# A change to a kernel

A Trainium2 kernel in Tile for eight cores. Each change is traced through the code before it is run; then its result is given, and at the end why.

## The inputs

From the reference program:

~~~python
D_MODEL = 1024
BATCH = 1
SEQ = 2048
DEPTH = 1
EPS = 1e-6
GRID_W = 64
D_MIX = D_MODEL
GLA_HEADS = 4
GLA_DK = 64
GLA_DV = 128
GLA_KEY_WIDTH = GLA_HEADS * GLA_DK
GLA_WIDTH = GLA_HEADS * GLA_DV
GLA_GATE_RANK = 16
GLA_GATE_NORM = 16.0
GLA_CHUNK = 64
ATT_HEADS = 8
ATT_KV_HEADS = 2
ATT_HEAD_DIM = 64
ATT_WIDTH = ATT_HEADS * ATT_HEAD_DIM
ATT_KV_WIDTH = ATT_KV_HEADS * ATT_HEAD_DIM
Q_BLOCK = 128
ROPE_THETA = 10000.0
N_GROUPS = 8
EXPERTS_PER_GROUP = 8
N_EXPERTS = N_GROUPS * EXPERTS_PER_GROUP
TOP_K = 2
D_EXPERT = 512
MOE_BLOCK = 128
IN_SIZES = (GLA_KEY_WIDTH, GLA_KEY_WIDTH, GLA_WIDTH, GLA_WIDTH,
            GLA_GATE_RANK, GLA_GATE_RANK,
            ATT_WIDTH, ATT_KV_WIDTH, ATT_KV_WIDTH)
D_IN = 2336
kernel_name = "hymba_gla_axialgqa_hmoe_encoder"
_drawn_inputs = setup_float32
def setup_float32(seed: int = 0) -> dict:
    key = jax.random.key(0)
    ks = jax.random.split(key, 24)
    f32 = jnp.float32
    L = DEPTH
    def nrm(k, shape, scale):
        return jax.random.normal(k, shape, f32) * scale
    def gain(k, shape):
        return 1.0 + 0.02 * jax.random.normal(k, shape, f32)
    return {
        "x": nrm(ks[0], (BATCH, SEQ, D_MODEL), 1.0),
        "norm1_gain": gain(ks[1], (L, D_MODEL)),
        "w_in": nrm(ks[2], (L, D_MODEL, D_IN), D_MODEL ** -0.5),
        "gla_up_fwd": nrm(ks[3], (L, GLA_GATE_RANK, GLA_KEY_WIDTH), GLA_GATE_RANK ** -0.5),
        "gla_up_fwd_bias": nrm(ks[4], (L, GLA_KEY_WIDTH), 0.1),
        "gla_up_bwd": nrm(ks[5], (L, GLA_GATE_RANK, GLA_KEY_WIDTH), GLA_GATE_RANK ** -0.5),
        "gla_up_bwd_bias": nrm(ks[6], (L, GLA_KEY_WIDTH), 0.1),
        "gla_out_gain": gain(ks[7], (L, GLA_DV)),
        "q_norm_gain": gain(ks[8], (L, ATT_HEAD_DIM)),
        "k_norm_gain": gain(ks[9], (L, ATT_HEAD_DIM)),
        "att_out_gain": gain(ks[10], (L, ATT_WIDTH)),
        "w_out": nrm(ks[11], (L, D_MIX, D_MODEL), D_MIX ** -0.5),
        "norm2_gain": gain(ks[12], (L, D_MODEL)),
        "w_group": nrm(ks[13], (L, D_MODEL, N_GROUPS), D_MODEL ** -0.5),
        "b_group": nrm(ks[14], (L, N_GROUPS), 0.01),
        "w_expert": nrm(ks[15], (L, D_MODEL, N_EXPERTS), D_MODEL ** -0.5),
        "b_expert": nrm(ks[16], (L, N_EXPERTS), 0.01),
        "w_gate": nrm(ks[17], (L, N_EXPERTS, D_MODEL, D_EXPERT), D_MODEL ** -0.5),
        "w_up": nrm(ks[18], (L, N_EXPERTS, D_MODEL, D_EXPERT), D_MODEL ** -0.5),
        "w_down": nrm(ks[19], (L, N_EXPERTS, D_EXPERT, D_MODEL), D_EXPERT ** -0.5),
        "final_gain": gain(ks[20], (D_MODEL,)),
    }
def setup_float32(seed=0):
    import zlib
    import numpy as np
    out = dict(_drawn_inputs(seed))
    spreads = {}
    factors = {'gla_up_fwd_bias': 3.561,
     'gla_up_bwd_bias': 3.391,
     'gla_out_gain': 4.837,
     'q_norm_gain': 3.353,
     'k_norm_gain': 3.331,
     'att_out_gain': 3.208,
     'norm2_gain': 3.112,
     'b_group': 5.544,
     'b_expert': 5.631,
     'final_gain': 2.943}
    for name, (base, spread) in spreads.items():
        noise = np.random.default_rng([zlib.crc32(name.encode()), seed]).standard_normal(out[name].shape)
        drawn = base * np.exp(spread * noise) if base else spread * noise
        out[name] = __import__('jax').numpy.asarray(drawn.astype(out[name].dtype))
    for name, factor in factors.items():
        out[name] = (out[name] * factor).astype(out[name].dtype)
    return out
def setup_inputs():
    return {k: jnp.asarray(v).astype(jnp.bfloat16) for k, v in setup_float32(0).items()}
~~~

## The kernel

This version passes the check below. Parts that the changes do not touch are left out, as marked.

~~~python
import numpy as np
import concourse.bass as bass
import concourse.tile as tile
from concourse import mybir
from concourse.libnrt import PhysicalAddress, get_dma_mask_from_physical, logical_to_physical_core_id
from contextlib import ExitStack
F32 = mybir.dt.float32
F16 = mybir.dt.float16
BF = mybir.dt.bfloat16
I32 = mybir.dt.int32
U32 = mybir.dt.uint32
AF = mybir.ActivationFunctionType
ALU = mybir.AluOpType
AX = mybir.AxisListType
G8 = [list(range(8))]
# ... lines 16 to 22 left out
def _tables():
    T = 2048
# ... lines 25 to 35 left out
    ct = np.zeros((8, 128, 80), np.float32)
# ... lines 37 to 50 left out
    ct = ct.reshape(8 * 128, 80)
# ... lines 52 to 69 left out
def front(tc, ins, es, pp, tap):
    nc = tc.nc
    V, S, Gp, PE = nc.vector, nc.scalar, nc.gpsimd, nc.tensor
    R = {}
# ... lines 74 to 84 left out
    S.dma_start(out=g1b[:], in_=ins["norm1_gain"][0:1, :].broadcast_to([128, 1024]))
    cst = base.tile([128, 1184], F32, name="cst")
    S.dma_start(out=cst[:], in_=cst_d[:, :])
    R["cst"] = cst
    idf = cst[:, 0:128]
    idb = base.tile([128, 128], BF, name="idb")
# ... lines 91 to 100 left out
        S.activation(out, ss, AF.Ln, bias=epst[:], scale=1.0 / n)
        S.activation(out, out, AF.Exp, scale=-0.5)
# ... lines 103 to 109 left out
    ct = base.tile([128, 80], F32, name="ct")
    S.dma_start(out=ct[:], in_=ct_d[bass.ds(pid * 128, 128), :])
    R["ct"] = ct
    rtb = base.tile([128, 2, 2, 64], F32, name="rtb")
    S.dma_start(out=rtb[:].rearrange("p a b c -> p (a b c)"), in_=rt_d[bass.ds(pid * 128, 128), :])
    qg = base.tile([128, 64], BF, name="qg")
    kg = base.tile([128, 64], BF, name="kg")
    S.dma_start(out=qg[:], in_=ins["q_norm_gain"][0:1, :].broadcast_to([128, 64]))
    S.dma_start(out=kg[:], in_=ins["k_norm_gain"][0:1, :].broadcast_to([128, 64]))
# ... lines 119 to 198 left out
    with tc.collective(replica_groups=G8, shared_outs=[KV[:]], sems=1) as cc:
        cc.remote_dma_broadcast_einops(KV[:], send[:], remote_sem=cc.sems[0], repeat="R p f -> S p R f")
        cc.wait_inc(cc.sems[0], 16, acquire=[KV[:]])
    QA = pB.tile([128, 8, 256], F16, name="QA")
    QB = pB.tile([128, 8, 256], F16, name="QB")
    for t in range(2):
# ... lines 205 to 213 left out
        tp = pp.tile([128, 8, 128], F16, name="tpq", tag="T", bufs=2)
# ... lines 215 to 217 left out
        tp = pp.tile([128, 8, 128], F16, name="tpq", tag="T", bufs=2)
        for h in range(8):
            PE.transpose(tp[:, h], qhh[:, h].rearrange("p a d -> p (a d)"), idh[:])
        S.copy(QB[:, :, ts_], tp[:])
    QD = KD = zs = upf = bif = gt = blast = qs = ks = qd = kl = E1 = dec = Vg = klN = klNv = KVc = gsend = Am = G2 = s16 = fl = ogb = None
# ... lines 223 to 243 left out
        S.dma_start(out=upb[0:16, :, 0:64], in_=ins["gla_up_fwd"][0].rearrange("r (h d) -> r h d", h=4))
        S.dma_start(out=upb[16:32, :, 64:128], in_=ins["gla_up_bwd"][0].rearrange("r (h d) -> r h d", h=4))
        V.tensor_copy(upf[:], upb[:])
        bi = pG.tile([128, 4], BF, name="bi")
        S.dma_start(out=bi[0:64, :], in_=ins["gla_up_fwd_bias"][0].rearrange("(h d) -> d h", h=4))
        S.dma_start(out=bi[64:128, :], in_=ins["gla_up_bwd_bias"][0].rearrange("(h d) -> d h", h=4))
        bif = pG.tile([128, 4], F32, name="bif")
        V.tensor_copy(bif[:], bi[:])
    def gla_b():
        nonlocal gt, blast, qs, ks, qd, kl, E1, dec, s16, fl
# ... lines 254 to 274 left out
        fl = lambda a: a.rearrange("p h t -> p (h t)")
        rmf = rm[:].rearrange("p a b -> p (a b)")
        V.tensor_tensor_scan(fl(bb[0:64]), rmf[0:64], fl(la[0:64]), 0.0, ALU.mult, ALU.add)
        V.tensor_tensor_scan(fl(bb[64:128])[:, ::-1], rmf[64:128, ::-1], fl(la[64:128])[:, ::-1], 0.0, ALU.mult, ALU.add)
# ... lines 279 to 283 left out
        for lo, ir, il in ((0, 31, 63), (64, 32, 0)):
            sl = slice(lo, lo + 64)
            V.tensor_tensor(d14[sl], b4[sl], b4[sl, :, ir:ir + 1].broadcast_to([64, 16, 64]), ALU.subtract)
            V.tensor_tensor(d34[sl], b4[sl, :, il:il + 1].broadcast_to([64, 16, 64]), b4[sl], ALU.subtract)
            V.tensor_copy(blast[sl], b4[sl, :, il])
# ... lines 289 to 298 left out
        Gp.tensor_tensor(qd[:], QD[:], E2[:], ALU.mult)
        dec = pB.tile([128, 4, 4], F32, name="dec")
        S.activation(dec[:].rearrange("p h n -> p (h n)"), blast[:], AF.Exp, scale=s16)
    def gla_c():
        nonlocal Vg
        Vg = pB.tile([128, 2, 512], F32, name="Vg")
        for t in range(2):
            ps = pp.tile([128, 512], F32, name="ps_gv", tag="G", bufs=1)
            proj_nat(ps[:], t, 512, 512)
            S.copy(Vg[:, t], ps[:])
# ... lines 309 to 319 left out
    def gla_d():
        nonlocal KVc, gsend
        KVc = pB.tile([128, 4, 4, 128], F32, name="KVc")
        for t in range(2):
            for c in range(2):
# ... lines 325 to 328 left out
                if c == 0:
                    S.copy(KVc[:, t * 2 + c], ps[:])
# ... lines 331 to 336 left out
        V.tensor_reduce(gsend[:, 512:516], bl4, AX.X, ALU.add)
        for eng, lo, order in ((V, 0, (0, 1, 2, 3)), (Gp, 64, (3, 2, 1, 0))):
            sl = slice(lo, lo + 64)
            prev = KVc[sl, order[0]]
            for n in order[1:]:
                eng.tensor_tensor(gs[sl], prev, bc(dec[sl, :, n], 2, 128), ALU.mult)
                eng.tensor_tensor(gs[sl], gs[sl], KVc[sl, n], ALU.add)
                prev = gs[sl]
    def gla_e():
        nonlocal Am
        Am = []
        mk = pB.tile([128, 2, 128], I32, name="mk")
        V.tensor_copy(mk[:], cst[:, 128:384].rearrange("p (a c) -> p a c", a=2))
        Ab = gt["g1"][:].rearrange("p h t -> p (h t)")[:, 0:512].rearrange("p (h c) -> p h c", h=4)
        Gp.memset(Ab, 0.0)
        for t in range(2):
            A2 = pB.tile([128, 4, 128], F32, name=f"A{t}")
            Gp.memset(A2[:], 0.0)
            ts_ = slice(t * 128, (t + 1) * 128)
# ... lines 356 to 363 left out
    def gla_f():
        nonlocal G2, ogb
        ogb = pB.tile([128, 128], BF, name="ogb")
        S.dma_start(out=ogb[:], in_=ins["gla_out_gain"][0:1, :].broadcast_to([128, 128]))
        G2 = pB.tile([128, 2, 512], F32, name="G2")
        for t in range(2):
# ... lines 370 to 378 left out
            Gp.tensor_tensor(G2[:, t].rearrange("p (h e) -> p h e", h=4), den[:].rearrange("p (h e) -> p h e", h=4),
                             bc(ogb[:], 1, 4), ALU.mult)
            yield
    pH = pX = GST = st = None
    def exchange():
        nonlocal pH, pX, GST, st
# ... lines 385 to 388 left out
        pX = tc.alloc_tile_pool(name="gstx", bufs=1, side="right")
        R["pools"], R["pH"] = (pT, pB), pH
        R["pp"] = pp
        GST = pX.tile([128, 8, 516], F32, name="GST")
        with tc.collective(replica_groups=G8, shared_outs=[GST[:]], sems=1) as cc:
            cc.remote_dma_broadcast_einops(GST[:], gsend[:], remote_sem=cc.sems[0], repeat="R p f -> S p R f")
            cc.wait_inc(cc.sems[0], 16, acquire=[GST[:]])
        st = [pH.tile([128, 4, 128], F32, name=f"st{n}") for n in range(4)]
    aob = pB.tile([128, 512], BF, name="aob")
    S.dma_start(out=aob[:], in_=ins["att_out_gain"][0:1, :].broadcast_to([128, 512]))
    R["xs"] = xs
    mT = [base.tile([128, 2, 8, 128], BF, name=f"mT{t}") for t in range(2)]
    att_rs = [base.tile([128, 1], F32, name=f"att_rs{t}") for t in range(2)]
    att_ss = [base.tile([128, 4], F32, name=f"att_ss{t}") for t in range(2)]
    R["mT"], R["att_rs"] = mT, att_rs
    def kA(v, half, q2, ab, rows=slice(0, 128)):
        j = half * 4 + q2 * 2
        return KV[rows, j:j + 2, v * 512 + ab * 256:v * 512 + ab * 256 + 256]
    nms, Oalls = {}, {}
    Sx, Px, Tx, Cx = {}, {}, {}, {}
    def st_S(u):
        t, hp, half, hh = u
        ts_ = slice(t * 128, (t + 1) * 128)
# ... lines 412 to 416 left out
        for q2 in range(2):
            rows = slice(q2 * 64, q2 * 64 + 64)
            PE.matmul(S_[:, q2 * 512:(q2 + 1) * 512], QB[rows, hp * 2 + hh, ts_], kA(v, half, q2, 1, rows),
# ... lines 420 to 424 left out
        V.tensor_reduce(nm[:, hh, half:half + 1], S_[:], AX.X, ALU.max, negate=True)
        Pt = Px[u] = pT.tile([128, 1024], F16, name="Pt", bufs=3)
        S.activation(Pt[:], S_[:], AF.Exp, bias=nm[:, hh, half:half + 1])
    def st_T(u, i):
        Pt = Px.pop(u)
        tp = pp.tile([128, 8, 128], F16, name="tpp", tag="T", bufs=2)
        for k in range(8):
            PE.transpose(tp[:, k], Pt[:, k * 128:(k + 1) * 128], idh[:])
        PT = Cx[u] = pT.tile([128, 8, 128], F16, name="PT", bufs=3)
        (S.copy if i % 4 == 3 else V.tensor_copy)(PT[:], tp[:])
    def st_P(u, i):
        t, hp, half, hh = u
        v = hp // 2
        PT = Cx.pop(u)
# ... lines 439 to 443 left out
        S.copy(Oalls[t, hp][:, hh, half], Ot[:])
    def att_pair(t, hp):
# ... lines 446 to 467 left out
        if hp == 3:
            tot = pT.tile([128, 1], F32, name="ao_tot")
            V.tensor_reduce(tot[:], att_ss[t][:], AX.X, ALU.add)
            rsq(att_rs[t][:], tot[:], 512)
    wops = {}
    def w_op_a(t, src, k0, nk):
        hl_ = wops[t, k0] = pT.tile([128, 2, nk * 128], BF, name=f"wop{nk}")
        S.copy(hl_[:, 0], src)
        V.tensor_tensor(hl_[:, 1], src, hl_[:, 0], ALU.subtract)
    def w_op_b(t, k0, nk):
        hl_ = wops.pop((t, k0))
        tp = pp.tile([128, 2, nk, 128], BF, name="tpw", tag="T", bufs=2)
        for hl in range(2):
            for k in range(nk):
                PE.transpose(tp[:, hl, k], hl_[:, hl, k * 128:(k + 1) * 128], idb[:])
        V.tensor_copy(mT[t][:, :, k0:k0 + nk], tp[:])
    def gla_states():
        Lj = GST[:, :, 512:516].rearrange("p j h -> p h j")
        Wl = pX.tile([128, 4, 8, 8], F32, name="Wl")
        Ws = pX.tile([128, 4, 8], F32, name="Ws")
        Bt = ct[:, 0:64]
        for h in range(4):
            Gp.tensor_tensor(Wl[:, h], Bt.rearrange("p (j i) -> p j i", j=8), bc(Lj[:, h], 1, 8), ALU.mult)
        V.tensor_reduce(Ws[:], Wl[:], AX.X, ALU.add)
        S.activation(Ws[:], Ws[:], AF.Exp, scale=s16)
        V.tensor_tensor(Ws[:], Ws[:], bc(ct[:, 64:72], 1, 4), ALU.mult)
        Sin = pX.tile([128, 4, 128], F32, name="Sin")
# ... lines 495 to 501 left out
        for eng, lo, order in ((Gp, 64, (3, 2, 1, 0)), (V, 0, (0, 1, 2, 3))):
            sl = slice(lo, lo + 64)
            S.copy(st[order[0]][sl], Sin[sl])
            for a, b in zip(order[:-1], order[1:]):
                src = (Sin if a == order[0] else st[a])[sl]
                eng.tensor_tensor(st[b][sl], src, bc(dec[sl, :, a], 2, 128), ALU.mult)
                eng.tensor_tensor(st[b][sl], st[b][sl], KVc[sl, a], ALU.add)
    def gla_out(t):
# ... lines 510 to 519 left out
        S.copy(og[:], psf)
        S.activation(sq[:], psf, AF.Square)
        ss = pT.tile([128, 4], F32, name="ogss")
        V.tensor_reduce(ss[:], sq[:].rearrange("p (h e) -> p h e", h=4), AX.X, ALU.add)
        rs = pT.tile([128, 4], F32, name="ogrs")
        rsq(rs[:], ss[:], 128)
        Gp.tensor_tensor(sq[:], og[:], G2[:, t], ALU.mult)
        Gp.tensor_tensor(G2[:, t].rearrange("p (h e) -> p h e", h=4), sq[:].rearrange("p (h e) -> p h e", h=4),
                         bc(rs[:], 2, 128), ALU.mult)
    def filler():
# ... lines 530 to 539 left out
        pX.release()
        R["pR1b"] = tc.alloc_tile_pool(name="ring1b", bufs=1, side="right")
        R["load"](None, 4)
# ... lines 543 to 563 left out
        R["cc"].remote_dma_broadcast_einops(R["infs"][0][:], R["info"][0][:], remote_sem=R["cc"].sems[1],
                                            repeat="R p f -> S p R f")
# ... lines 566 to 571 left out
    late = []
    with tc.manual_schedule(engines={mybir.EngineType.PE}):
        st_S(units[0])
        st_S(units[1])
        for i, u in enumerate(units):
# ... lines 577 to 581 left out
            while late and late[0][0] <= i:
                late.pop(0)[1]()
# ... lines 584 to 586 left out
            if half == 1 and hh == 1:
                att_pair(t, hp)
                late.append((i + 3, lambda t=t, hp=hp: w_op_b(t, 4 + hp, 1)))
        for _ in fill:
            pass
        for _, f in late:
            f()
    return R
def weight_ring(tc, ins, R):
    nc = tc.nc
    V, S, Gp = nc.vector, nc.scalar, nc.gpsimd
    base = R["base"]
    pR = R["pR"] = tc.alloc_tile_pool(name="ring", bufs=1, side="right")
    pL = R["pL"] = tc.alloc_tile_pool(name="tail", bufs=1, side="right")
    N1, N2 = R["ring"] = RING
# ... lines 602 to 609 left out
    R["h_all"] = nc.dram_tensor("h_all", [2, 1024, 1024], BF)
    R["info"] = [pL.tile([128, 8], F32, name=f"info{t}") for t in range(2)]
    for t in range(2):
        Gp.memset(R["info"][t][:], 0.0)
    R["infs"] = [base.tile([128, 8, 8], F32, name=f"infs{t}") for t in range(2)]
# ... lines 615 to 619 left out
    def load(late, upto, after=None):
        while R["wnext"] < upto:
            m = R["wnext"]
            slot = (m + 2) % (N1 + 2 + N2)
            if slot >= N1 and "pR1b" not in R or slot >= N1 + 2 and late is None:
                return
            pool, tag, n = (pR, "w1", N1) if slot < N1 else (R["pR1b"], "w1b", 2) if slot < N1 + 2 else (late, "w2", N2)
            e, kind = m // 3, m % 3
            src = ins[("w_gate", "w_up", "w_down")[kind]][0, bass.ds(pid * 8 + e, 1)]
# ... lines 629 to 632 left out
            if after is not None:
                Gp.tensor_copy(t[:, 0, 0:1], after)
            d = nc.sync.dma_start(out=t[:], in_=src.rearrange("o (k p) c -> p (o k) c", p=128))
            if after is not None:
# ... lines 637 to 643 left out
    def landing(late):
# ... lines 645 to 647 left out
        pool, tag, n = (pR, "w1", N1) if slot < N1 else (R["pR1b"], "w1b", 2) if slot < N1 + 2 else (late, "w2", N2)
        return pool.tile([128, 4, 1024], BF, name="land", tag=tag, bufs=n)
    R["landing"] = landing
    def weights(e, late):
        load(late, 3 * e + 3)
        return [R["wt"][3 * e + j] for j in range(3)]
    R["weights"], R["load"] = weights, load
    def start(after):
        for j in range(2):
            Gp.tensor_copy(wout[j][:, 0, 0:1], after)
# ... lines 658 to 664 left out
        Gp.tensor_copy(g2T[:], g2b[:])
        nc.sync.dma_start(out=fgb[:], in_=ins["final_gain"][:].unsqueeze(0).broadcast_to([128, 1024]))
        Gp.tensor_tensor(wrf[:], wr[:], bc(g2T[:], 2, 72), ALU.mult)
        Gp.tensor_copy(wr2[:, 0], wrf[:])
        Gp.tensor_tensor(wr2[:, 1], wrf[:], wr2[:, 0], ALU.subtract)
        load(None, N1 - 2)
    R["start"] = start
def tail_h(tc, R, pp, tap, t):
    nc = tc.nc
    V, S, Gp, PE = nc.vector, nc.scalar, nc.gpsimd, nc.tensor
    pL, mT, wout, xs = R["pL"], R["mT"][t], R["wout"], R["xs"]
    h = R["h"] = pL.tile([128, 1024], F32, name="h")
    for part in range(2):
        ps = pp.tile([128, 1024], F32, name="ps_h", tag="S", bufs=2)
        for i in range(8):
            k, hl = part * 4 + i // 2, i % 2
            for n in range(2):
                PE.matmul(ps[:, n * 512:(n + 1) * 512], mT[:, hl, k], wout[part][:, k % 4, n * 512:(n + 1) * 512],
# ... lines 683 to 691 left out
    for n in range(2):
        c = slice(n * 512, n * 512 + 512)
        V.scalar_tensor_tensor(h[:, c], ps[:, c], R["att_rs"][t][:], h[:, c], ALU.mult, ALU.add)
        S.copy(hb[:, 0, c], h[:, c])
    for n in range(2):
        c = slice(n * 512, n * 512 + 512)
        V.tensor_tensor(hb[:, 1, c], h[:, c], hb[:, 0, c], ALU.subtract)
    hd = R["h_all"][t]
    if t == 0:
        R["ccm"] = tc.collective(replica_groups=G8, shared_outs=[hd, R["infs"][0][:]], sems=2)
        cc = R["cc"] = R["ccm"].__enter__()
        cc.remote_dma_broadcast_einops(hd, hb[:, 0], remote_sem=cc.sems[0], repeat="R p f -> S (R p) f")
    yield
def tail_route(tc, R, pp, tap, t, hook=None):
    nc = tc.nc
    V, S, Gp, PE = nc.vector, nc.scalar, nc.gpsimd, nc.tensor
    pL, h, hb, idb, info, oh64, brow = R["pL"], R["h"], R["hb"], R["idb"], R["info"], R["oh64"], R["brow"]
    IOT = R["cst"][:, 640:1152]
# ... lines 710 to 716 left out
    for hl in range(2):
        tp = pp.tile([128, 8, 128], BF, name="tpm", tag="T", bufs=2)
        for k in range(8):
            PE.transpose(tp[:, k], hb[:, hl, k * 128:(k + 1) * 128], idb[:])
        (V.tensor_copy if hl == 0 else S.copy)(hT[:, hl], tp[:])
        yield
    pl = pp.tile([128, 72], F32, name="ps_lg", tag="G", bufs=1)
    for j, (a, b) in enumerate(((0, 0), (0, 1), (1, 0))):
# ... lines 725 to 738 left out
    V.tensor_scalar(oh[:], IOT[:, 0:8], inf(0), None, ALU.is_equal)
# ... lines 740 to 743 left out
    V.tensor_reduce(el[:], sel[:].rearrange("p (g e) -> p e g", g=8), AX.X, ALU.add)
# ... lines 745 to 757 left out
    for j in (1, 2):
        eid = sm("eid", 1)
        V.tensor_scalar(eid[:], inf(0), 8.0, inf(j), ALU.mult, ALU.add)
        if t == 0 and j == 1:
            V.tensor_scalar(oh64[:], IOT[:, 0:64], eid[:], None, ALU.is_equal)
        else:
            V.scalar_tensor_tensor(oh64[:], IOT[:, 0:64], eid[:], oh64[:], ALU.is_equal, ALU.add)
def stage2(tc, ins, outs, R, pp, tap, late):
    nc = tc.nc
    V, S, Gp, PE = nc.vector, nc.scalar, nc.gpsimd, nc.tensor
    cst, ct, idb, idh, rsq, fgb = R["cst"], R["ct"], R["idb"], R["idh"], R["rsq"], R["fgb"]
    info, oh64, h_all, g2T = R["info"], R["oh64"], R["h_all"], R["g2T"]
    U, ONE, IOT, TOK = cst[:, 384:512], cst[:, 512:640], cst[:, 640:1152], cst[:, 1152:1168]
    PB = dict(tag="S", bufs=2)
    PT_ = dict(tag="T", bufs=2)
    PO = dict(tag="O", bufs=1)
    p2 = tc.alloc_tile_pool(name="moe", bufs=1)
    pX = tc.alloc_tile_pool(name="xg", bufs=3)
    p3 = tc.alloc_tile_pool(name="rt", bufs=1)
    iota16 = p2.tile([128, 384], F16, name="iota16")
    V.tensor_copy(iota16[:], IOT[:, 0:384])
    UB = p2.tile([128, 2, 128], BF, name="UB")
    V.tensor_copy(UB[:].rearrange("p a b -> p (a b)"), cst[:, 384:640])
    UH, ONH = UB[:, 0], UB[:, 1]
    UM = p2.tile([128, 128], BF, name="UM")
    V.tensor_tensor(UM[:], U, ONE, ALU.subtract)
    infs = R["infs"]
    R["cc"].wait_inc(R["cc"].sems[0], 16, acquire=[h_all[0]])
    R["cc"].wait_inc(R["cc"].sems[1], 16, acquire=[infs[0][:]])
    R["ccm"].__exit__(None, None, None)
    vals = p3.tile([128, 16, 12], F16, name="vals")
    V.memset(vals[:, :, 10:12], 1.0)
    V.tensor_copy(vals[:, :, 0], cst[:, 1168:1184])
    V.tensor_copy(vals[:, :, 1], TOK)
    O1 = p3.tile([128, 16, 384], F16, name="O1")
# ... lines 793 to 796 left out
    def place(t):
        c = slice(t * 8, t * 8 + 8)
        V.tensor_scalar(mem[:, c], infs[t][:, :, 0], ct[:, 72:73], None, ALU.is_equal)
        V.tensor_tensor_scan(cum[:, 0:t * 8 + 8], ONH[:, 0:t * 8 + 8], mem[:, 0:t * 8 + 8], 0.0, ALU.mult, ALU.add)
        pq = pp.tile([128, 8], F32, name="ps_pos", **PO)
        PE.matmul(pq[:], UM[:], mem[:, c], start=True, stop=False)
        PE.matmul(pq[:], ONH, cum[:, c], start=False, stop=True)
        ia = infs[t]
# ... lines 805 to 807 left out
    def onehots(t):
        c = slice(t * 8, t * 8 + 8)
        ia = infs[t]
# ... lines 811 to 813 left out
        for i in range(t * 8, t * 8 + 8):
            V.tensor_scalar(O1[:, i], iota16[:], -1.0e4, gp[:, i:i + 1], ALU.add, ALU.is_equal)
# ... lines 816 to 818 left out
        for i in range(t * 8, t * 8 + 8):
            for s in range(3):
                PE.matmul(psl[0][:, s], O1[:, i, s * 128:(s + 1) * 128], vals[:, i], start=i == 0 and s == 0,
                          stop=i == 15 and s == 2, skip_group_check=True)
    def early():
        onehots(0)
    mset = tc.manual_schedule(engines={mybir.EngineType.PE, mybir.EngineType.DVE, mybir.EngineType.Pool})
    mset.__enter__()
    with tc.collective(replica_groups=G8, shared_outs=[h_all[1], infs[1][:]], sems=2) as cc:
        th = tail_h(tc, R, pp, tap, 1)
        next(th)
# ... lines 830 to 836 stand in the diff
        cc.remote_dma_broadcast_einops(h_all[1], R["hb"][:, 0], remote_sem=cc.sems[0], repeat="R p f -> S (R p) f")
# ... lines 838 to 844 stand in the diff
    psl = psl[0]
    sl = p2.tile([128, 3, 12], F32, name="sl")
    sv = p2.tile([128, 3, 4], F16, name="sv")
    S.copy(sv[:, :, 0:2], psl[:, :, 0:2])
    S.copy(sv[:, :, 2:4], psl[:, :, 8:10])
    I8 = bc(IOT[:, 1:9], 1, 3)
    Ma = p3.tile([128, 3, 8], F32, name="Ma")
    Mb = p3.tile([128, 3, 8], F32, name="Mb")
    Mm = p3.tile([128, 3, 8], BF, name="Mm")
    V.tensor_tensor(Ma[:], I8, bc(psl[:, :, 2], 2, 8), ALU.is_equal)
    V.tensor_tensor(Mb[:], I8, bc(psl[:, :, 3], 2, 8), ALU.is_equal)
    V.tensor_tensor(Mm[:], Ma[:], Mb[:], ALU.add)
    pq = pp.tile([128, 3, 8], F32, name="ps_pos2", **PO)
# ... lines 858 to 860 left out
    q2 = p2.tile([128, 3, 8], F32, name="q2")
    V.tensor_copy(sl[:], psl[:])
    V.scalar_tensor_tensor(q2[:], Mm[:], -1.0e4, pq[:], ALU.mult, ALU.add)
    O2 = p2.tile([128, 8, 3, 128], F16, name="O2")
    O2T = p2.tile([128, 8, 3, 128], F16, name="O2T")
    eidx = p2.tile([128, 8], I32, name="eidx")
    ers = p2.tile([128, 8], F32, name="ers")
    X = {}
    rows = h_all[:].rearrange("t r f -> (t r) f")
    def expert_rows(es, **kw):
        e0, n = es[0], len(es)
        pe = pp.tile([128, n, 4], F32, name="ps_er", **kw)
        for e in es:
            for s in range(3):
                V.tensor_scalar(O2[:, e, s], iota16[:, 0:128], -1.0e4, q2[:, s, e:e + 1], ALU.add, ALU.is_equal)
            for s in range(3):
                PE.matmul(pe[:, e - e0], O2[:, e, s], sv[:, s], start=s == 0, stop=s == 2)
        ec = slice(e0, e0 + n)
# ... lines 879 to 886 stand in the diff
    hidx = p2.tile([128, 3], I32, name="hidx")
    V.tensor_copy(hidx[:], sl[:, :, 0])
    oi = p2.tile([128, 36], I32, name="oi")
    oif = p3.tile([128, 3], F32, name="oif")
# ... lines 891 to 897 stand in the diff
    V.tensor_tensor(oif[:], oif[:], sl[:, :, 1], ALU.add)
    V.tensor_copy(oi[:, 0:3], oif[:])
# ... lines 900 to 911 stand in the diff
    gte = p2.tile([128, 3, 8], F32, name="gte")
    V.tensor_tensor(gte[:], Ma[:], bc(gat[:, :, 0], 2, 8), ALU.mult)
    V.tensor_tensor(Mb[:], Mb[:], bc(gat[:, :, 1], 2, 8), ALU.mult)
    V.tensor_tensor(gte[:], gte[:], Mb[:], ALU.add)
    mset.__exit__(None, None, None)
    p3.release()
    pp.release()
    pp = R["pp"] = tc.alloc_tile_pool(name="pp3", bufs=1, space=bass.MemoryType.PSUM)
    PB, PT_, PO = dict(tag="S", bufs=3), dict(tag="T", bufs=1), dict(tag="O", bufs=1)
    p4 = tc.alloc_tile_pool(name="ex", bufs=2)
    Y = p4.tile([128, 8, 1024], BF, name="Y", bufs=1)
# ... lines 923 to 929 stand in the diff
            PE.transpose(px[:, k], xs_[:, k * 128:(k + 1) * 128], idh[:])
        V.tensor_tensor(xT[:], px[:], bc(g2T[:], 2, 128), ALU.mult)
    st_ = {}
    cn = p2.tile([128, 64], F32, name="cn")
    gc = p2.tile([128, 4, 8], F32, name="gc")
    fl = p2.tile([128, 8], F32, name="fl")
    fli = p2.tile([128, 1], I32, name="fli")
    Rot = p2.tile([128, 128], F16, name="Rot")
    RotB = p2.tile([128, 128], BF, name="RotB")
# ... lines 939 to 973 stand in the diff
            Gp.tensor_scalar(O2g[:, s], O2[:, e, s], gte[:, s, e:e + 1], None, ALU.mult)
        tp = pp.tile([128, 3, 128], F32, name="tpo", **PT_)
        for s in range(3):
            PE.matmul(tp[:, s], O2g[:, s], (idh if s < 2 else Rot)[:], start=True, stop=True)
        S.copy(O2T[:, e], tp[:])
    def gate_up(e, j):
        if j == 0:
            st_[e] = (R["weights"](e, late), pp.tile([128, 2, 4, 128], F32, name="ps_gu", **PB),
                      p4.tile([128, 4, 128], F32, name="sg"), p4.tile([128, 4, 128], BF, name="hT"))
        ws, pgu, sg, hT = st_[e]
        xT = xTs[e]
        for f in range(4):
            for k in range(8):
                PE.matmul(pgu[:, j, f], ws[j][:, k, f * 128:(f + 1) * 128], xT[:, k], start=k == 0, stop=k == 7)
        if j == 0:
            S.activation(sg[:], pgu[:, 0], AF.Silu)
        else:
            V.tensor_tensor(hT[:], sg[:], pgu[:, 1], ALU.mult)
    def down(e):
        ws, pgu, sg, hT = st_.pop(e)
        wd = ws[2]
        py = pp.tile([128, 1024], F32, name="ps_y", **PB)
        for n in range(2):
# ... lines 997 to 1016 stand in the diff
                spare = R["landing"](late)
# ... lines 1018 to 1028 stand in the diff
    with nc.allow_low_precision(reason="row numbers below 2^24"):
        tc.keep_in_program_order(V.tensor_reduce(im[:, 8:9], o2a[:, :, 1], AX.X, ALU.add))
    tc.keep_in_program_order(V.tensor_copy(im[:, 0:8], o2a[:, :, 0]))
    V.tensor_scalar(im[:], im[:], -1, None, ALU.add)
    def scatter(src, idx):
        i = Gp.indirect_dma_start(out=out2, out_offset=bass.IndirectOffsetOnAxis(ap=idx, axis=0),
                                  in_=src, in_offset=None, bounds_check=2047, oob_is_err=False).ins
        tc.declare_no_dep(i, group="scatter", reason="every scatter writes rows of its own")
# ... lines 1037 to 1043 stand in the diff
            rs = p4.tile([128, 1], F32, name="zrs")
# ... lines 1045 to 1054 stand in the diff
                    S.activation(zq[:, c], pz[:, c], AF.Square, accum_out=ss[:, n:n + 1])
            V.tensor_tensor(zf, (z if s < 2 else pz)[:], fgb[:], ALU.mult)
            V.tensor_tensor(ss[:, 2:3], ss[:, 0:1], ss[:, 1:2], ALU.add)
            rsq(rs[:], ss[:, 2:3], 1024)
            V.tensor_scalar(zo, zf, rs[:], None, ALU.mult)
            for arm in tc.SwitchCoreId([mybir.EngineType.Pool], n=128):
                rank = arm.logical % 8
                first = logical_to_physical_core_id(arm.logical - rank, arm.node_id_4)
                if rank:
                    to = PhysicalAddress.from_phys(first)
                    cc.remote_dma(land[s][rank // 4][:, rank % 4, :], land[s][0][:, 0, :], remote_sem=cc.sems[s], pid=to.pnc,
                                  routing_id=to.rid, dma_engine_mask=get_dma_mask_from_physical(int(arm) % 128, first))
                else:
                    if s == 0:
                        scatter(land[s][0][:, 0, :], oia[:, 0, s:s + 1])
                        cc.wait_entry_barrier(synchronizes=[])
                    inc = 0
                    for r in range(1, 8):
                        peer = logical_to_physical_core_id(arm.logical + r, arm.node_id_4)
                        inc += bin(get_dma_mask_from_physical(peer, first)).count("1")
                    cc.wait_inc(cc.sems[s], inc, acquire=[l[:] for l in land[s]])
                    if s < 2:
# ... lines 1077 to 1085 stand in the diff
    late.release()
    flag = nc.values_load(fli[0:1, 0:1], min_val=0, max_val=3)
    with tc.If(flag > 0):
        for r in range(8):
            Gp.indirect_dma_start(out=out2, out_offset=bass.IndirectOffsetOnAxis(ap=im[:, r:r + 1], axis=0),
                                  in_=land[2][r // 4][:, r % 4, :], in_offset=None, bounds_check=2047, oob_is_err=False)
        with tc.If(flag > 1):
            dense(tc, ins, outs, R, R["pp"], infs, h_all)
    p2.release()
def dense(tc, ins, outs, R, pp, inf_all, h_all):
    nc = tc.nc
    V, S, PE = nc.vector, nc.scalar, nc.tensor
    cst, idb, fgb, rsq = R["cst"], R["idb"], R["fgb"], R["rsq"]
    IOT = cst[:, 640:1152]
# ... lines 1100 to 1104 left out
    for r in range(8):
        for t in range(2):
            for j in (1, 2):
# ... lines 1108 to 1110 left out
                V.tensor_scalar(o[:], IOT[:, 0:64], eid[:], inf_all[t][:, r, j + 2:j + 3], ALU.is_equal, ALU.mult)
# ... lines 1112 to 1132 left out
    for t in range(2):
        with tc.For_i(0, NT, 1) as r:
            nc.sync.dma_start(out=hb[:], in_=h_all[t, bass.ds(r * 128, 128), :])
            V.tensor_copy(ss[:], rstd[:, bass.ds(r, 1), t])
            V.tensor_scalar(xb[:], hb[:], ss[:], None, ALU.mult)
            tp = pp.tile([128, 8, 128], BF, name="d_tp", tag="T", bufs=1)
            for k in range(8):
                PE.transpose(tp[:, k], xb[:, k * 128:(k + 1) * 128], idb[:])
            V.tensor_tensor(xT[:], tp[:], bc(R["g2T"][:], 2, 128), ALU.mult)
            V.tensor_copy(acc[:], hb[:])
            with tc.For_i(0, NE, 1) as e:
                nc.sync.dma_start(out=wg[:], in_=ins["w_gate"][0, bass.ds(e, 1)].rearrange("o (k p) c -> p (o k) c", p=128))
                nc.sync.dma_start(out=wu[:], in_=ins["w_up"][0, bass.ds(e, 1)].rearrange("o (k p) c -> p (o k) c", p=128))
                nc.sync.dma_start(out=wd[:], in_=ins["w_down"][0, bass.ds(e, 1)].rearrange("o (k p) c -> p (o k) c", p=128))
                V.tensor_copy(gcol[:], gflat[:, bass.ds(r * 128 + t * 64 + e, 1)])
                pgu = pp.tile([128, 2, 4, 128], F32, name="d_gu", tag="S", bufs=3)
                for f in range(4):
                    for j, wm in enumerate((wg, wu)):
# ... lines 1151 to 1163 left out
            nc.sync.dma_start(out=out2[bass.ds(r * 256 + t * 128, 128), :], in_=zo[:])
# ... lines 1165 to 1172 left out
def kernel(tc, ins, outs, tap=None):
# ... lines 1174 to 1176 left out
    with ExitStack() as es:
        pp = tc.alloc_tile_pool(name="pp1", bufs=1, space=bass.MemoryType.PSUM)
        R = front(tc, ins, es, pp, tap)
        pp = R["pp"]
        R["cap"], R["dense_n"] = CAP, DENSE_N
# ... lines 1182 to 1190 left out
~~~

## The check

Each version is built for the chip and then run in the instruction-level simulator with its race detector on. The run must end, and the outputs must be finite and agree with the reference within bounds. A version can fail by a data race, a semaphore race, a deadlock, NaN or inf, wrong values, a read of memory that it has not written, or a refusal by the build. The simulator fills memory that was never written with NaN and refuses most reads of bytes that still belong to an earlier tile. Tile gives a tile its slot at its first write; tiles of one tag take their slots in the order in which the code first writes them, while other ready work may be reordered; a deadlock over slots is found when the kernel is built. The race detector takes semaphore waits and drains, with what follows from them, as order. Queue order serves between TensorE's matmuls and transposes, except in the row-tile case below; on another engine it does not order a compute instruction's write after an earlier compute instruction's read, whatever the distance. It also counts as data races, when nothing orders them, two engines on one PSUM bank and 32-partition quadrant, reads included; two matmuls from different row tiles of one tiling mode into one bank and quadrant; and two Pool instructions in which different Q7 cores both read or both write the same 16 partitions, the cores being counted from each operand's start partition. A wait on an engine's compute instruction covers its earlier compute instructions. Most reads of SBUF or PSUM bytes last written under another tensor's name are refused, padding included.

## Change 1, to the kernel above

~~~diff
--- before.py
+++ after.py
@@ -830,7 +830,7 @@
         place(0)
         for _ in th:
             pass
-        R["load"](late, 6)
+        R["load"](late, 7)
         for _ in tail_route(tc, R, pp, tap, 1, early):
             pass
         cc.remote_dma_broadcast_einops(infs[1][:], R["info"][1][:], remote_sem=cc.sems[1], repeat="R p f -> S p R f")
@@ -838,7 +838,7 @@
         table(0)
         cc.wait_inc(cc.sems[1], 16, acquire=[infs[1][:]])
         cc.wait_inc(cc.sems[0], 16, acquire=[h_all[1]])
-    R["load"](late, 7, after=infs[1][:, 0, 0:1])
+    R["load"](late, 8, after=infs[1][:, 0, 0:1])
     place(1)
     onehots(1)
     table(1)
@@ -879,8 +879,11 @@
         V.tensor_copy(eidx[:, ec], pe[:, :, 0])
         V.tensor_reduce(ers[:, ec], pe[:, :, 2:4], AX.X, ALU.add)
     def fetch(e):
-        X[e] = pX.tile([128, 1024], BF, name="X")
-        Gp.indirect_dma_start(out=X[e][:], out_offset=None, in_=rows,
+        if 3 <= e < 7:
+            X[e] = R["mT"][(e - 3) // 2][:, (e - 3) % 2].rearrange("p k c -> p (k c)")
+        else:
+            X[e] = pX.tile([128, 1024], BF, name="X")[:]
+        Gp.indirect_dma_start(out=X[e], out_offset=None, in_=rows,
                               in_offset=bass.IndirectOffsetOnAxis(ap=eidx[:, e:e + 1], axis=0))
     expert_rows([0], tag="T", bufs=2)
     fetch(0)
@@ -891,7 +894,6 @@
     expert_rows([1, 2], tag="T", bufs=2)
     fetch(1)
     fetch(2)
-    R["load"](late, sum(R["ring"]) + 2, after=X[1][:, 0:1])
     pc = pp.tile([128, 64], F32, name="ps_cnt", **PO)
     PE.matmul(pc[:], ONE, oh64[:], start=True, stop=True)
     V.tensor_scalar(oif[:], sl[:, :, 10], -1.0e6, 1.0e6, ALU.mult, ALU.add)
@@ -900,12 +902,13 @@
     V.memset(oi[:, 3:4], 0)
     V.tensor_copy(oi[:, 4:36].bitcast(F16), pc[:])
     H = p2.tile([128, 3, 1024], BF, name="H")
-    for s in range(3):
-        Gp.indirect_dma_start(out=H[:, s, :], out_offset=None, in_=rows,
-                              in_offset=bass.IndirectOffsetOnAxis(ap=hidx[:, s:s + 1], axis=0))
     oia = p2.tile([128, 8, 36], I32, name="oia")
     with tc.collective(replica_groups=G8, shared_outs=[oia[:]], sems=1) as cc:
         cc.remote_dma_broadcast_einops(oia[:], oi[:], remote_sem=cc.sems[0], repeat="R p f -> S p R f")
+        R["load"](late, sum(R["ring"]) + 2, after=X[1][:, 0:1])
+        for s in range(3):
+            Gp.indirect_dma_start(out=H[:, s, :], out_offset=None, in_=rows,
+                                  in_offset=bass.IndirectOffsetOnAxis(ap=hidx[:, s:s + 1], axis=0))
         cc.wait_inc(cc.sems[0], 16, acquire=[oia[:]])
     gat = p3.tile([128, 3, 2], F32, name="gat")
     V.tensor_tensor(gat[:], sl[:, :, 4:8:2], sl[:, :, 5:9:2], ALU.add)
@@ -923,7 +926,7 @@
     xTs = {}
     def gather_x(e):
         xs_ = p4.tile([128, 1024], F16, name="xs")
-        V.tensor_scalar(xs_[:], X.pop(e)[:], ers[:, e:e + 1], None, ALU.mult)
+        V.tensor_scalar(xs_[:], X.pop(e), ers[:, e:e + 1], None, ALU.mult)
         px = pp.tile([128, 8, 128], F16, name="ps_x", **PO)
         xT = xTs[e] = p4.tile([128, 8, 128], BF, name="xT")
         for k in range(8):
@@ -939,35 +942,37 @@
     tv = p2.tile([128, 2], F16, name="tv")
     o2 = p2.tile([128, 2], I32, name="o2")
     o2a = p2.tile([128, 8, 2], I32, name="o2a")
-    V.tensor_reduce(cn[:], oia[:, :, 4:36].bitcast(F16).rearrange("p r c -> p c r"), AX.X, ALU.add)
-    V.tensor_reduce(gc[:, 0], cn[:].rearrange("p (g e) -> p g e", e=8), AX.X, ALU.add)
-    V.tensor_scalar(gc[:, 1], gc[:, 0], 0.5, -256.0, ALU.mult, ALU.add)
-    V.tensor_scalar(gc[:, 1], gc[:, 1], 0.0, None, ALU.max)
-    V.scalar_tensor_tensor(gc[:, 2], IOT[:, 0:8], ct[:, 72:73], gc[:, 1], ALU.is_lt, ALU.mult)
-    V.tensor_reduce(fl[:, 3:5], gc[:, 1:3], AX.X, ALU.add)
-    V.tensor_tensor(fl[:, 5:6], fl[:, 4:5], TOK[:, 0:1], ALU.add)
-    V.tensor_scalar(fl[:, 6:7], fl[:, 5:6], 127.5, None, ALU.is_lt)
-    kof = p2.tile([128, 2], I32, name="kof")
-    V.tensor_copy(kof[:, 0:1], fl[:, 5:6])
-    V.tensor_scalar(kof[:, 1:2], kof[:, 0:1], 127, None, ALU.bitwise_and)
-    V.tensor_copy(fl[:, 7:8], kof[:, 1:2])
-    V.tensor_scalar(Rot[:], iota16[:, 0:128], fl[:, 7:8], sl[:, 2, 10:11], ALU.is_equal, ALU.mult)
-    V.tensor_copy(RotB[:], Rot[:])
-    V.scalar_tensor_tensor(tv[:, 0:1], sl[:, 2, 1:2], 1.0, sl[:, 2, 10:11], ALU.add, ALU.mult)
-    V.tensor_tensor(tv[:, 1:2], tv[:, 0:1], fl[:, 6:7], ALU.mult)
-    V.tensor_reduce(fl[:, 0:1], cn[:], AX.X, ALU.max)
-    V.tensor_reduce(fl[:, 1:2], gc[:, 0], AX.X, ALU.max)
-    V.tensor_scalar(fl[:, 2:3], fl[:, 1:2], 2.0 * R["cap"][1] + 0.5, None, ALU.is_gt)
-    V.scalar_tensor_tensor(fl[:, 2:3], fl[:, 0:1], R["cap"][0] + 0.5, fl[:, 2:3], ALU.is_gt, ALU.max)
-    V.tensor_scalar(fl[:, 1:2], fl[:, 3:4], R["cap"][2] + 0.5, None, ALU.is_gt)
-    V.scalar_tensor_tensor(fli[:], fl[:, 2:3], 2.0, fl[:, 1:2], ALU.mult, ALU.add)
+    def third_prep():
+        V.tensor_reduce(cn[:], oia[:, :, 4:36].bitcast(F16).rearrange("p r c -> p c r"), AX.X, ALU.add)
+        V.tensor_reduce(gc[:, 0], cn[:].rearrange("p (g e) -> p g e", e=8), AX.X, ALU.add)
+        V.tensor_scalar(gc[:, 1], gc[:, 0], 0.5, -256.0, ALU.mult, ALU.add)
+        V.tensor_scalar(gc[:, 1], gc[:, 1], 0.0, None, ALU.max)
+        V.scalar_tensor_tensor(gc[:, 2], IOT[:, 0:8], ct[:, 72:73], gc[:, 1], ALU.is_lt, ALU.mult)
+        V.tensor_reduce(fl[:, 3:5], gc[:, 1:3], AX.X, ALU.add)
+        V.tensor_tensor(fl[:, 5:6], fl[:, 4:5], TOK[:, 0:1], ALU.add)
+        V.tensor_scalar(fl[:, 6:7], fl[:, 5:6], 127.5, None, ALU.is_lt)
+        kof = p2.tile([128, 2], I32, name="kof")
+        V.tensor_copy(kof[:, 0:1], fl[:, 5:6])
+        V.tensor_scalar(kof[:, 1:2], kof[:, 0:1], 127, None, ALU.bitwise_and)
+        V.tensor_copy(fl[:, 7:8], kof[:, 1:2])
+        V.tensor_scalar(Rot[:], iota16[:, 0:128], fl[:, 7:8], sl[:, 2, 10:11], ALU.is_equal, ALU.mult)
+        V.tensor_copy(RotB[:], Rot[:])
+        V.scalar_tensor_tensor(tv[:, 0:1], sl[:, 2, 1:2], 1.0, sl[:, 2, 10:11], ALU.add, ALU.mult)
+        V.tensor_tensor(tv[:, 1:2], tv[:, 0:1], fl[:, 6:7], ALU.mult)
+        V.tensor_reduce(fl[:, 0:1], cn[:], AX.X, ALU.max)
+        V.tensor_reduce(fl[:, 1:2], gc[:, 0], AX.X, ALU.max)
+        V.tensor_scalar(fl[:, 2:3], fl[:, 1:2], 2.0 * R["cap"][1] + 0.5, None, ALU.is_gt)
+        V.scalar_tensor_tensor(fl[:, 2:3], fl[:, 0:1], R["cap"][0] + 0.5, fl[:, 2:3], ALU.is_gt, ALU.max)
+        V.tensor_scalar(fl[:, 1:2], fl[:, 3:4], R["cap"][2] + 0.5, None, ALU.is_gt)
+        V.scalar_tensor_tensor(fli[:], fl[:, 2:3], 2.0, fl[:, 1:2], ALU.mult, ALU.add)
     def third_rows():
         pr = pp.tile([128, 2], F32, name="ps_rot", **PT_)
         PE.matmul(pr[:], Rot[:], tv[:], start=True, stop=True)
         V.tensor_copy(o2[:], pr[:])
-        with tc.collective(replica_groups=G8, shared_outs=[o2a[:]], sems=1) as cc:
-            cc.remote_dma_broadcast_einops(o2a[:], o2[:], remote_sem=cc.sems[0], repeat="R p f -> S p R f")
-            cc.wait_inc(cc.sems[0], 16, acquire=[o2a[:]])
+        cm = tc.collective(replica_groups=G8, shared_outs=[o2a[:]], sems=1)
+        cc = cm.__enter__()
+        cc.remote_dma_broadcast_einops(o2a[:], o2[:], remote_sem=cc.sems[0], repeat="R p f -> S p R f")
+        return cm, cc
     def combine_op(e):
         O2g = p4.tile([128, 3, 128], F16, name="O2g")
         for s in range(3):
@@ -997,20 +1002,31 @@
             for f in range(4):
                 PE.matmul(py[:, n * 512:(n + 1) * 512], hT[:, f], wd[:, f, n * 512:(n + 1) * 512], start=f == 0, stop=f == 3)
         S.copy(Y[:, e], py[:])
-    with tc.manual_schedule(engines={mybir.EngineType.PE}):
+    with tc.manual_schedule(engines={mybir.EngineType.PE, mybir.EngineType.DVE, mybir.EngineType.Pool}):
         gather_x(0)
         expert_rows([3, 4, 5, 6, 7], **PT_)
+        for e in range(3, 8):
+            fetch(e)
         for e in range(8):
+            if e == 7:
+                pz0 = [pp.tile([128, 512], F32, name=f"ps_z0{n}", **kw) for n, kw in enumerate((PT_, PO))]
+                for q in range(6):
+                    for n in range(2):
+                        PE.matmul(pz0[n][:], O2T[:, q, 0], Y[:, q, n * 512:(n + 1) * 512], start=q == 0, stop=False)
             gate_up(e, 0)
             if e < 7:
                 gather_x(e + 1)
-            if e < 5:
-                fetch(e + 3)
+            if 2 < e < 7:
+                combine_op(2 * e - 6)
             if e:
                 down(e - 1)
             gate_up(e, 1)
+            if e == 2:
+                third_prep()
+            if 2 < e < 7:
+                combine_op(2 * e - 5)
             if e == 3:
-                third_rows()
+                cm, cc = third_rows()
             if e == 7:
                 land = [[R["landing"](late) for _ in range(2)] for _ in range(3)]
                 land = land[1:] + land[:1]
@@ -1018,11 +1034,16 @@
                 merged, zf = spare[:, 0, :], spare[:, 2:4, :].rearrange("p a b -> p (a b)").bitcast(F32)
                 tc.keep_in_program_order(Gp.memset(land[2][0][:, 1:4], 0.0))
                 tc.keep_in_program_order(Gp.memset(land[2][1][:], 0.0))
-            if e > 1:
-                combine_op(e - 2)
-        combine_op(6)
+                for n in range(2):
+                    PE.matmul(pz0[n][:], O2T[:, 6, 0], Y[:, 6, n * 512:(n + 1) * 512], start=False, stop=False)
         down(7)
-        combine_op(7)
+        pz1 = pp.tile([128, 1024], F32, name="ps_z1", **PB)
+        for q in range(4):
+            PE.matmul(pz1[:, 0:512], O2T[:, q, 1], Y[:, q, 0:512], start=q == 0, stop=False)
+        for n in range(2):
+            PE.matmul(pz0[n][:], O2T[:, 7, 0], Y[:, 7, n * 512:(n + 1) * 512], start=False, stop=True)
+        cc.wait_inc(cc.sems[0], 16, acquire=[o2a[:]])
+        cm.__exit__(None, None, None)
     tc.keep_in_program_order(S.preload_act_table_set("natural_log_exp_and_others"))
     out2 = outs[0][0]
     im = p2.tile([128, 9], I32, name="im")
@@ -1037,7 +1058,8 @@
         tc.add_to_no_dep_group("scatter", i)
     with tc.collective(replica_groups=G8, shared_outs=[l[:] for ls in land for l in ls], sems=3) as cc:
         for s in range(3):
-            pz = pp.tile([128, 1024], F32, name="ps_z", **PB)
+            pz = pz1 if s == 1 else pp.tile([128, 1024], F32, name="ps_z", **PB) if s == 2 else None
+            zh = [pz0[n][:] if s == 0 else pz[:, n * 512:(n + 1) * 512] for n in range(2)]
             z = p4.tile([128, 1024], F32, name="z", bufs=1)
             zq = p4.tile([128, 1024], BF, name="zsq", bufs=1)
             ss = p4.tile([128, 3], F32, name="zss")
@@ -1045,10 +1067,10 @@
             zo = land[s][0][:, 0, :]
             for n in range(2):
                 c = slice(n * 512, n * 512 + 512)
-                for e in range(8):
+                for e in range(8 if s == 0 else 4 if s == 1 and n == 0 else 0, 8):
                     PE.matmul(pz[:, c], O2T[:, e, s], Y[:, e, c], start=e == 0, stop=e == 7 and s < 2)
                 if s < 2:
-                    V.tensor_tensor(z[:, c], pz[:, c], H[:, s, c], ALU.add)
+                    V.tensor_tensor(z[:, c], zh[n], H[:, s, c], ALU.add)
                     S.activation(zq[:, c], z[:, c], AF.Square, accum_out=ss[:, n:n + 1])
                 else:
                     PE.matmul(pz[:, c], RotB[:], H[:, s, c], start=False, stop=True)
@@ -1077,9 +1099,14 @@
                         for r in range(1 if s == 0 else 0, 8):
                             scatter(land[s][r // 4][:, r % 4, :], oia[:, r, s:s + 1])
         l8 = [land[2][r // 4][:, r % 4, :] for r in range(8)]
-        V.tensor_tensor(merged, l8[0], l8[1], ALU.add)
+        lo, hi = slice(0, 512), slice(512, 1024)
+        pm = pp.tile([128, 512], F32, name="ps_m", **PO)
+        for r in range(8):
+            PE.matmul(pm[:], idb[:], l8[r][:, hi], start=r == 0, stop=r == 7)
+        V.tensor_tensor(merged[:, lo], l8[0][:, lo], l8[1][:, lo], ALU.add)
         for r in range(2, 8):
-            V.tensor_tensor(merged, merged, l8[r], ALU.add)
+            V.tensor_tensor(merged[:, lo], merged[:, lo], l8[r][:, lo], ALU.add)
+        S.copy(merged[:, hi], pm[:])
         scatter(merged, im[:, 8:9])
     p4.release()
     pX.release()
~~~

### Trace

1. Hunks in order.
 - `load(late, 6)` becomes 7, and the load gated on `infs[1]` goes from 7 to 8.
 - `fetch(e)` for e = 3..6 targets halves of `mT`; other e keep pool `xg` (bufs=3).
 - The gated `load(late, sum(R["ring"]) + 2, ...)` and the three `H` fetches move inside the `oia` collective, between send and wait.
 - `X.pop(e)` loses its `[:]`.
 - The count arithmetic becomes `third_prep()`, called at e == 2. `third_rows` now returns an open collective.
 - The expert block makes DVE and Pool manual as well as PE. All fetches come first, and `combine_op` runs at e = 3..6.
 - `pz0` (two banks, tags T and O) and `pz1` (tag S) start the combine early.
 - The last loop uses them. The upper half of the merge goes through PE into `pm` (tag O).

2. Weight ring. `slot = (m + 2) % (N1 + 2 + N2)`; RING's value is left out. `load(late, 7)` adds m = 6 without an `after` if it was not already loaded, and the gated call adds m = 7. Does m = 7 meet a live buffer? Any slot it takes is allocated by tag, so its first write waits for the previous tile's release. If the slot belonged to `wout`, the readers are the `tail_h` matmuls, which precede it in program order and wait on nothing later. With `after`, the Pool copy into `t[:, 0, 0:1]` and then the full DMA write the same tile, which is a tracked write-after-write. The total `sum(R["ring"]) + 2` is unchanged, so the tag order of m is the same.

3. `mT` as landing space. `mT[t]` is [128, 2, 8, 128] BF. `R["mT"][(e - 3) // 2][:, (e - 3) % 2]` gives e=3: mT0 half 0; e=4: mT0 half 1; e=5: mT1 half 0; e=6: mT1 half 1. Each is [128, 8, 128], contiguous, flattened to 1024 BF, which is the row size of `rows`. Last readers of the old contents are `PE.matmul(ps..., mT[:, hl, k], ...)` in `tail_h`, t = 1 being issued well before. The DMA writes the same tile name, so the write-after-read is visible to Tile and the later DVE read is under the owning name. `base` is still in use afterwards for `idb` and `cst`. `dense` as printed reads no `mT`.

4. Does `fetch(7)` block Pool for ever? The X allocations are 0, 1, 2, 7; the fourth takes X[0]'s slot, freed by the DVE `tensor_scalar` of `gather_x(0)`, which is earlier in DVE order and needs only `fetch(0)` and `ers`. Its index comes from `expert_rows([3, 4, 5, 6, 7])`, also earlier on DVE and PE. Pool proceeds.

5. `oia` block on Pool: send `oi`, gated load, H fetches, wait. The send needs DVE's `oi` and PE's `pc`, neither behind Pool work in this block. The load reads `X[1][:, 0:1]`; X[1] is now an access pattern and slices normally. `hidx` is computed before. H is written once and read only in the last loop. The wait on `oia` still precedes every printed read of it, `third_prep` included.

6. `third_prep` inputs: `oia`, `IOT`, `ct`, `TOK`, `iota16`, `sl`. `p3` has been released by then, but `sl`, `iota16`, `cn` and `gc` are from `p2`, and the others are constants in `base`. It writes Rot, RotB, tv, fl and fli. First Rot reader: `combine_op(0)` at e = 3, after e = 2. `third_rows` at e = 3 uses Rot and tv, also afterwards. `fli` is read by `values_load` at the very end.

7. Combine indices: e=3 gives 0 and 1, e=4 gives 2 and 3, e=5 gives 4 and 5, e=6 gives 6 and 7. All eight O2T columns exist before e = 7. Each needs O2 of its expert (0..2 earlier, 3..7 by `expert_rows`) and `gte`. `O2g` has bufs=2: Pool waits on PE's matmuls two calls back, which depend on Pool only through earlier work.

8. PSUM in `pp3`: S is 3 × 4 KiB = 6 banks, T one, O one; total eight. Tag T runs ps_er, tpo(0), tpo(1), ps_rot, tpo(2..7), then ps_z00. Tag O runs ps_x(0..7), then ps_z01, then ps_m. `gather_x(7)` is at e = 6 and the last combine too, so nothing wants T or O between pz0's first matmul and its DVE read. `pm` then takes O after `z` for n = 1 is formed. No slot cycle appears.

9. Accumulation by hand. pz0[n]: q = 0 start, q = 1..5 at e = 7's top (Y[:, 5] came from `down(5)` at e = 6); q = 6 after `down(6)`; q = 7 with stop after `down(7)`. Eight terms. pz1 first half: q = 0..3 early, then e = 4..7 with start False. Second half: 0..7. s = 2 runs all eight plus RotB. The PSUM notes in the Trainium skill say `first_mm` clears a whole bank on the written quadrants; is any half sharing a bank? Each half is 512 fp32 = 2 KiB, its own bank, so the interleaved groups keep their bits. For s = 0 `range(8, 8)` is empty and `pz` = None is touched by neither `zh` nor `(z if s < 2 else pz)`.

10. S tag: gu(7), y(6), y(7), pz1, then ps_z for s = 2. Four predecessors are freed by DVE `hT` and ACT copies; pz1 takes a slot whose readers are earlier. PE does not wait on itself.

11. DVE order at a middle trip, e = 4: xs(5), xT(5), hT(4). xT(5) waits on transposes that PE issues after `gate_up(4, 0)`; PE's later `gate_up(4, 1)` needs only xT(4) and weights. hT(4) waits for it and for Silu. At e = 7: only hT(7). At e = 0, hT(0) likewise. No crossing of the two queues.

12. The open `o2a` collective. The send at e = 3 reads `o2`, never rewritten; `o2a` is read only after `cc.wait_inc(cc.sems[0], 16, acquire=[o2a[:]])`. The name `cc` is not rebound between. Pool at e = 7 runs the memsets of `land[2]` before that wait; these depend on earlier weight matmuls on this core, not on another core's later send. The next collective opens right after the exit. Could its increments hit the old wait? The printed remote sends there name its own `cc.sems[s]`; how the builder recycles semaphores is not shown, and the Trainium skill does not say, so no fault can be derived.

13. Merge. `PE.matmul(pm[:], idb[:], l8[r][:, hi], ...)`: BF identity with BF moving operand, 512 columns, fp32 out; legal. Who wrote `l8`? `zo` for index 0, memsets for `[:, 1:4]` and all of `land[2][1]`, and on rank 0 the acquired remote data. So zeros elsewhere, no NaN from unwritten bytes. DVE writes `merged[:, lo]`, ACT writes `merged[:, hi]`: disjoint, and ACT may read PSUM. The fp32 sum is at least as exact as the former BF chain. The scatter follows both.

14. Weighing. No printed line yields a certain or possible fault. The riskiest new access is the fetch into `mT`, closed by the tracked dependence on the `tail_h` matmuls through the same tile. Remaining doubt sits with three-engine manual order around the long-open collective, whose traced dependences all point backwards. The forecast is a pass.

Verdict before the run: it passes the check (chance of passing: 77 in 100).

### Result

The version passed the check.

## Why change 1 passed

A near version read memory that it had not written, or went out of bounds:

~~~text
concourse.bass_interp.WorkerFailure: Worker process crashed during simulation: 1 (exit code 1), 3 (exit code 1), 4 (exit code 1), 8 (exit code 1)
Worker 1 raised RuntimeError: Attempt to read data for sbuf tensor Rot_2637 (id: 365) accessed memory that's potentially conflicting with
- KV_314 (line 198, id: 48)
(The other workers' errors are in this exception's `raised`, and on stderr.)
~~~

From that version to this one (the hunks that bear on the fault; 7 others are left out):

~~~diff
--- before.py
+++ after.py
@@ -940,5 +943,5 @@
     o2 = p2.tile([128, 2], I32, name="o2")
     o2a = p2.tile([128, 8, 2], I32, name="o2a")
-    def third_rows():
+    def third_prep():
         V.tensor_reduce(cn[:], oia[:, :, 4:36].bitcast(F16).rearrange("p r c -> p c r"), AX.X, ALU.add)
         V.tensor_reduce(gc[:, 0], cn[:].rearrange("p (g e) -> p g e", e=8), AX.X, ALU.add)
@@ -963,4 +966,5 @@
         V.tensor_scalar(fl[:, 1:2], fl[:, 3:4], R["cap"][2] + 0.5, None, ALU.is_gt)
         V.scalar_tensor_tensor(fli[:], fl[:, 2:3], 2.0, fl[:, 1:2], ALU.mult, ALU.add)
+    def third_rows():
         pr = pp.tile([128, 2], F32, name="ps_rot", **PT_)
         PE.matmul(pr[:], Rot[:], tv[:], start=True, stop=True)
@@ -1002,13 +1006,24 @@
         gather_x(0)
         expert_rows([3, 4, 5, 6, 7], **PT_)
+        for e in range(3, 8):
+            fetch(e)
         for e in range(8):
+            if e == 7:
+                pz0 = [pp.tile([128, 512], F32, name=f"ps_z0{n}", **kw) for n, kw in enumerate((PT_, PO))]
+                for q in range(6):
+                    for n in range(2):
+                        PE.matmul(pz0[n][:], O2T[:, q, 0], Y[:, q, n * 512:(n + 1) * 512], start=q == 0, stop=False)
             gate_up(e, 0)
             if e < 7:
                 gather_x(e + 1)
-            if e < 5:
-                fetch(e + 3)
+            if 2 < e < 7:
+                combine_op(2 * e - 6)
             if e:
                 down(e - 1)
             gate_up(e, 1)
+            if e == 2:
+                third_prep()
+            if 2 < e < 7:
+                combine_op(2 * e - 5)
             if e == 3:
                 cm, cc = third_rows()
@@ -1020,9 +1035,12 @@
                 tc.keep_in_program_order(Gp.memset(land[2][0][:, 1:4], 0.0))
                 tc.keep_in_program_order(Gp.memset(land[2][1][:], 0.0))
-            if e > 1:
-                combine_op(e - 2)
-        combine_op(6)
+                for n in range(2):
+                    PE.matmul(pz0[n][:], O2T[:, 6, 0], Y[:, 6, n * 512:(n + 1) * 512], start=False, stop=False)
         down(7)
-        combine_op(7)
+        pz1 = pp.tile([128, 1024], F32, name="ps_z1", **PB)
+        for q in range(4):
+            PE.matmul(pz1[:, 0:512], O2T[:, q, 1], Y[:, q, 0:512], start=q == 0, stop=False)
+        for n in range(2):
+            PE.matmul(pz0[n][:], O2T[:, 7, 0], Y[:, 7, n * 512:(n + 1) * 512], start=False, stop=True)
         cc.wait_inc(cc.sems[0], 16, acquire=[o2a[:]])
         cm.__exit__(None, None, None)
~~~

The easiest break is a read of `Rot` before anything writes it. `combine_op` multiplies the third slice by it, `(idh if s < 2 else Rot)[:]`, and its only write is `V.tensor_scalar(Rot[:], ...)`.

In this version the write sits in `third_prep()`, called under `if e == 2`. The first `combine_op` runs under `if 2 < e < 7`: at e = 3, `combine_op(2 * e - 6)` is `combine_op(0)`. The write is traced first, so Tile makes the matmul wait for it.

In the near version the same arithmetic stood inside `third_rows()`, called at e = 3, while `if e > 1: combine_op(e - 2)` already ran `combine_op(0)` at e = 2. That matmul had no earlier write to depend on. The message says so: a read of `Rot_2637` met bytes of `KV_314`. It does not name the reader, but in the printed lines only `combine_op(0)` comes before the write: the `RotB` copy, the `pr` matmul and `combine_op(1)` to `combine_op(7)` all follow it.

In the kernel before the change the arithmetic ran straight-line ahead of the expert loop, which protected every reader.

The rule, from the check and the message, is that most reads of SBUF or PSUM bytes last written under another tensor's name are refused. On a chip the near version would multiply by stale data (not run).

The trace in hindsight. No step that the verdict needs is false, but details in three steps are. In step 6, `oia` is no constant in `base` but a tile of `p2`, and the first reader of `Rot` is the `RotB` copy inside `third_prep`, right after the write; `combine_op(0)` is the first reader outside it. In step 10, `pz1` is freed neither by `hT` nor by an ACT copy but by the DVE adds into `z`, which precede the `ps_z` of s = 2 in program order. In step 11, the trip e = 0 also has xs(1) and xT(1) before hT(0), in the order of the middle trip. Step 6 decided it: "First Rot reader: `combine_op(0)` at e = 3, after e = 2" recounts as 2·3 − 6 = 0 against a write at e = 2, exactly the order that the near version lacked. Steps 4 and 8 and the conclusions of 10 and 11 recount too: four `X` tiles on three slots, eight banks, and no crossing of queues. The pass settles, for the simulator, two doubts. Step 2 rested on the left-out RING and part of `load`; step 12 left open how semaphores are recycled around the open collective.

To carry over. When a computation moves from straight-line code into a helper called inside a loop, and its readers are rescheduled in that loop, work out the first trip of every reader and check that the helper's call comes earlier in program order.
